# A change to a kernel

A Trainium2 kernel in raw Bass. Each change is traced through the code before it is run; then its result is given, and at the end why.

## The inputs

From the reference program:

~~~python
D_MODEL = 1024
BATCH = 1
SEQ = 512
DEPTH = 2
DEC_BATCH = 8
DEC_SEQ = 8
PAST_LEN = 1024
PAGE_SIZE = 128
HEAD_DIM = 64
MIX_WIDTH = D_MODEL
H_A = (MIX_WIDTH // 2) // HEAD_DIM
D_A = H_A * HEAD_DIM
D_B = MIX_WIDTH - D_A
G_B = 8
DG_B = D_B // G_B
H_C = (MIX_WIDTH // 2) // HEAD_DIM
D_C = H_C * HEAD_DIM
D_D = MIX_WIDTH - D_C
CHUNK = 128
QBLOCK = 128
CONV_W = 3
D_FF = 4 * D_MODEL
N_EVEN = (DEPTH + 1) // 2
N_ODD = DEPTH // 2
EPS = 1e-6
FORGET_BIAS = 2.0
EVEN_WIDTHS = (D_A, D_A, D_A, H_A, D_B, D_B)
ODD_WIDTHS = (D_C, D_C, D_C, D_D, D_D, D_D)
kernel_name = "fox_sgu_stickbreak_shortconv_decoder_step"
~~~

The reference program's inputs, by name, type and shape:

~~~text
x_prompt: float32 [1, 512, 1024]
x_sample: float32 [8, 8, 1024]
cache_fox_k: float32 [1, 80, 128, 8, 64]
cache_fox_v: float32 [1, 80, 128, 8, 64]
cache_fox_logf: float32 [1, 80, 128, 8]
cache_sb_k: float32 [1, 80, 128, 8, 64]
cache_sb_v: float32 [1, 80, 128, 8, 64]
state_conv: float32 [1, 8, 2, 512]
page_table: int32 [8, 8]
g_mix: float32 [2, 1024]
g_mlp: float32 [2, 1024]
g_final: float32 [1024]
w_up: float32 [2, 1024, 4096]
w_down: float32 [2, 4096, 1024]
w_in_even: float32 [1, 1024, 2568]
b_forget: float32 [1, 8]
sgu_g: float32 [1, 512]
sgu_b: float32 [1, 512]
w_spatial: float32 [1, 8, 128, 128]
b_spatial: float32 [1, 8, 128]
w_out_even: float32 [1, 1024, 1024]
w_in_odd: float32 [1, 1024, 3072]
conv_w: float32 [1, 3, 512]
w_out_odd: float32 [1, 1024, 1024]
~~~

## The kernel

This version passes the check below. Parts that the changes do not touch are left out, as marked.

~~~python
import concourse.bass as bass
from concourse import mybir
from contextlib import ExitStack
def trunk(nc, x_prompt, x_sample, cache_fox_k, cache_fox_v, cache_fox_logf, cache_sb_k, cache_sb_v, state_conv,
          page_table, g_mix, g_mlp, g_final, w_up, w_down, w_in_even, b_forget, sgu_g, sgu_b, w_spatial,
          b_spatial, w_out_even, w_in_odd, conv_w, w_out_odd,
          y_prompt, y_sample, p_fox_k, p_fox_v, p_fox_logf, p_sb_k, p_sb_v, p_conv,
          s_fox_k, s_fox_v, s_fox_logf, s_sb_k, s_sb_v, s_conv, s_sgu_v):
    F32, F32R, I32, BF16 = mybir.dt.float32, mybir.dt.float32r, mybir.dt.int32, mybir.dt.bfloat16
    ALU, ACT, AX = mybir.AluOpType, mybir.ActivationFunctionType, mybir.AxisListType
    ds = bass.ds
    P = 128
    NP = x_prompt.shape[1]
    NB, NT = x_sample.shape[0], x_sample.shape[1]
# ... lines 15 to 21 left out
    DA = NH * HD
    CT = DA // P
    POOL = cache_fox_k.shape[1]
    PG = page_table.shape[1]
# ... lines 26 to 33 left out
    NK, NV, NKT = 8, 12, 4
# ... lines 35 to 41 left out
    with ctx:
# ... lines 43 to 67 left out
        after = place("after", [P, P], F32)
# ... lines 69 to 77 left out
        ones_w = ones[:, 0:1].broadcast_to([P, PG * P + NS])
# ... lines 79 to 81 left out
        pages = place("pages", [1, NB * PG], I32)
# ... lines 83 to 87 left out
        D_past = place("D_past", [P, PG, NB, NH], F32)
# ... lines 89 to 109 left out
        lf_raw = place("lf_raw", [NB * PG, P, NH], F32, vr_addr)
        lf_pos = place("lf_pos", [P, NH, NB, PG], F32, vr_addr + 4096)
        lf_suf = place("lf_suf", [P, NH, NB, PG], F32, vr_addr + 6144)
# ... lines 113 to 137 left out
        SP_ = place("SP_", [P, PG * P + NS], F32)
        PTS = place("PTS", [P, PG + 1, P], F32)
        OSB = place("OSB", [P, 2, P], F32)
        KTS = place("KTS", [P, NKT, DA], F32)
        KRX = place("KRX", [P, NK - 2, DA], F32)
        VRX = place("VRX", [P, NV - 8, DA], F32)
        x_addr = at[0]
        NF = place("NF", [P, 2, 2, NP], F32)
        D_T = place("D_T", [NB * NH, PG, P], F32, v_feat_addr + 2 * NP * 4)
        NBI = place("NBI", [P, NB // 2, NS], F32, v_feat_addr + 2 * NP * 4 + PG * P * 4)
        KP = place("KP", [P, 2, 2, NP], F32, x_addr)
        SK = place("SK", [P, PG * P + NS], F32, v_feat_addr + 2 * NP * 4)
# ... lines 150 to 155 left out
        S = {}
# ... lines 157 to 170 left out
        for i in range(NK):
            sems(f"k_in{i}")
        for i in range(NV):
            sems(f"v_in{i}")
        sems("mask_rows", "mask_set", "stored_v", "rec", "srec", "ttr_sample")
        for L in range(2):
            sems(f"nat_turned{L}", f"nat_dve{L}", f"nat_act{L}", f"q_block{L}",
                 f"ring{L}", f"scores{L}", f"page_scored{L}", f"av{L}", f"v_used{L}", f"sample_av{L}",
# ... lines 179 to 196 left out
        dn_v = [w_down[l].rearrange("(g k p) n -> g p k n", p=P, k=KT) for l in range(2)]
        in_v = [w_in_even[0].rearrange("(k p) n -> p k n", p=P), w_in_odd[0].rearrange("(k p) n -> p k n", p=P)]
        out_v = [w_out_even[0].rearrange("(k p) n -> p k n", p=P), w_out_odd[0].rearrange("(k p) n -> p k n", p=P)]
        FCOL = 3 * DA
        cache_k = [cache_fox_k, cache_sb_k]
        cache_v = [cache_fox_v, cache_sb_v]
        MLP_ORDER = [("up", 0), ("up", 1), ("down", 0), ("up", 2), ("down", 1), ("up", 3), ("down", 2), ("down", 3)]
        G_IN, G_OUT, G_MLP = [G_IN0, G_IN1], [G_OUT0, G_OUT1], [G_MLP0, G_MLP1]
        n_b = [2 * CT, 3 * CT]
        G_QKV = [G_IN[L] + n_b[L] for L in range(2)]
        TASKS = [(c, i) for c in range(CT) for i in range(TT - 1, -1, -1)]
        NTASK, NPAGE, PAIRS, SLOTS = len(TASKS), NB * PG, NB // 2, 20
        PPP = 2 * PG
        WID = [(i + 1) * P for c, i in TASKS]
        def page_of(n):
            p, q = divmod(n, PPP)
            hf, q = divmod(q, PG)
            b2, j4 = divmod(q, 4)
            return p, hf, b2, j4
        def page_row(n):
            p, hf, b2, j4 = page_of(n)
            return (2 * p + b2) * PG + hf * 4 + j4
        def extras(L, s):
            p, q = divmod(s, 4)
            if q == 1 and p >= 1:
                return [("sp", p - 1, x) for x in range(3)]
            if q == 2 and p < PAIRS:
                return [("new", p, 0)]
            if q == 3 and p < PAIRS - 1 and L == 0:
                return [("nf", p + 1, 0), ("nf", p + 1, 1)]
            return []
        def ring_order(L):
            order = [("nf", 0, 0), ("nf", 0, 1), ("fn", 0, 0), ("dr", 0, 0), ("dr", 0, 1)] if L == 0 else []
            for s in range(SLOTS + 1):
                if s < NTASK:
                    order.append(("page", 4 * s, 0))
                if 2 <= s < NTASK + 2:
                    order += [("p", s - 2, 0), ("p", s - 2, 1)]
                if s < NTASK:
                    order.append(("page", 4 * s + 1, 0))
                order += extras(L, s)
                if s < NTASK:
                    order += [("page", 4 * s + 2, 0), ("page", 4 * s + 3, 0)]
                if s % 4 == 0 and s >= 8:
                    order.append(("out", s // 4 - 2, 0))
            return order
        def copies_on_act(L, ev):
            kind, a, b = ev
            if kind == "new":
                return L == 1
            return (a if kind == "page" else b) % 2 == (1 if kind == "p" else 0) and kind not in ("out", "fn")
        RING = [ring_order(L) for L in range(2)]
        RING_NO = [{ev: g for g, ev in enumerate(RING[L])} for L in range(2)]
        def ring_copied(L, g):
            on_act = copies_on_act(L, RING[L][g])
            return f"ring_{'act' if on_act else 'dve'}{L}", sum(copies_on_act(L, ev) == on_act for ev in RING[L][:g + 1])
        def ring_bank(L, g):
# ... lines 254 to 264 stand in the diff
        N_LFQ = 20
        NAT = [[("g", i) for i in range(TT + 1)] + [("k", i) for i in range(TT + 1)] + [("v", i) for i in range(TT + 1)],
               [("k", i) for i in range(TT + 1)] + [("v", i) for i in range(TT + 1)]]
        def pa_tile(i):
            return PA[:, ds(i, 1), :].rearrange("p o t -> p (o t)")
        def pb_tile(i):
            return PB[:, ds(i, 1), :].rearrange("p o t -> p (o t)")
        def nat_counts(L, kind):
            n = max(n for n, (k, i) in enumerate(NAT[L]) if k == kind) + 1
            return (n + 1) // 2, n // 2
        def nat_src(kind, c, i):
            t = {"k": PA[:, CT + c, :], "v": PA[:, 2 * CT + c, :], "g": PB[:, CT + c, :]}[kind]
            return t[:, i * P:min((i + 1) * P, T)]
        def nat_bank(L, n):
            kind = NAT[L][n][0]
            return B[4 + n % 2] if kind == "g" else B[4 + n % 4] if kind == "k" else B[n % 4]
        def nat_dst(kind, i):
            t = {"k": KN, "v": VN, "g": GN}[kind]
            return t[:, i, :] if i < TT else t[0:NS, i, :]
        N_STORES = 3 + 2
        block = ctx.enter_context(nc.Block())
        @block.sync
        def _(sp):
            for h in range(2):
                cols = slice(h * DM // 2, (h + 1) * DM // 2)
                sp.dma_start(XN[:, 0:TT, cols], x_prompt[0].rearrange("(i p) d -> p i d", p=P)[:, :, cols]).then_inc(S["x_in"], 16)
                sp.dma_start(XN[0:NS, TT, cols], x_sample.rearrange("b t d -> (b t) d")[:, cols]).then_inc(S["x_in"], 16)
                if h == 0:
                    sp.dma_start(vec_rows[0:2 * KT, :], g_mix.rearrange("l (k p) -> (l k) p", p=P)).then_inc(S["vec_in"], 16)
                    sp.dma_start(vec_rows[2 * KT:4 * KT, :], g_mlp.rearrange("l (k p) -> (l k) p", p=P)).then_inc(S["vec_in"], 16)
                    sp.dma_start(vec_rows[4 * KT:5 * KT, :], g_final.rearrange("(k p) -> k p", p=P)).then_inc(S["vec_in"], 16)
                    sp.dma_start(vec_rows[5 * KT:n_vec, :], conv_w[0].rearrange("w (k p) -> (w k) p", p=P)).then_inc(S["vec_in"], 16)
            sp.dma_start(pages[0:1, :], page_table.rearrange("(o a) b -> o (a b)", o=1)).then_inc(S["pt_in"], 16)
            sp.dma_start(bf[:, :], b_forget[0:1, :].partition_broadcast(P)).then_inc(S["small_in"], 16)
            def load_weights(view, col0):
                def body(g, i, u, more):
                    sp.wait_ge(S["w_low"], g + 1)
                    sp.dma_start(WR[u][:, :, :], view[:, :, ds(i * P + col0, P)]).then_inc(S[f"w_loaded{u}"], 16)
                return body
            for L in range(2):
                side = FCOL + (NH if L == 0 else 0)
                for u in range(2):
                    load_weights(in_v[L], side)(G_IN[L] + u, u, u, None)
                if L == 0:
                    sp.dma_start(WF[:, :, :], in_v[0][:, :, FCOL:FCOL + P]).then_inc(S["wf_in"], 16)
                unit_loop(sp, load_weights(in_v[L], side + 2 * P), G_IN[L] + 2, 2)
                if L == 0:
                    for q in range(NPAGE - N_LFQ, NPAGE):
                        v = sp.value_load(pages[0:1, q:q + 1], min_val=0, max_val=POOL - 1)
                        sp.dma_start(lf_raw[q:q + 1, :, :], cache_fox_logf[0][ds(v, 1)]).then_inc(S["lfq_in"], 16)
                unit_loop(sp, load_weights(in_v[L], side + 4 * P), G_IN[L] + 4, n_b[L] - 4)
                unit_loop(sp, load_weights(in_v[L], 0), G_QKV[L], 3 * CT)
                def load_k(n):
                    v = sp.value_load(pages[0:1, page_row(n):page_row(n) + 1], min_val=0, max_val=POOL - 1)
                    if n >= NK:
                        sp.wait_ge(S[f"ring{L}"], RING_NO[L][("page", n - NK, 0)] + 1)
                    elif n == 2:
                        sp.wait_ge(S["stored_kn"], 32 * (L + 1))
                        if L == 0:
                            sp.wait_ge(S["nat_turned0"], NG)
                        else:
                            sp.wait_ge(S["ue_set"], 1)
                    sp.dma_start(k_slot(n), cache_k[L][0][ds(v, 1)].rearrange("o p h d -> (o p) (h d)")
                                 ).then_inc(S[f"k_in{n % NK}"], 16)
                for u in range(2):
# ... lines 330 to 335 stand in the diff
                    view = up_v[L] if kind == "up" else dn_v[L][grp]
                    unit_loop(sp, load_weights(view, grp * DM if kind == "up" else 0), g, KT)
                    g += KT
            for i in (TT, 0, 1, 2, 3):
                if i == TT:
                    sp.wait_ge(S["y_scaled"], 1)
                    sp.dma_start(y_sample.rearrange("b t d -> (b t) d"), XN[0:NS, TT, :]).then_inc(S["y_stored"], 16)
                else:
                    sp.wait_ge(S["y_scaled"], i + 2)
                    sp.dma_start(y_prompt[0].rearrange("(i p) d -> p i d", p=P)[:, i, :], XN[:, i, :]).then_inc(S["y_stored"], 16)
            sp.wait_ge(S["y_stored"], (TT + 1) * 16)
            sp.wait_ge(S["stored"], N_STORES * 16)
            sp.wait_ge(S["stored_kn"], 4 * 16)
            sp.wait_ge(S["stored_v"], 4 * 16)
        @block.gpsimd
        def _(pool):
            g = nc.gpsimd
            g.memset(ident[:], 0.0).then_inc(S["zeroed"], 1)
            pool.wait_ge(S["zeroed"], 1)
            g.affine_select(out=ident[:], in_=ident[:], compare_op=ALU.not_equal, fill=1.0, base=0, pattern=[[-1, P]], channel_multiplier=1).then_inc(S["ident_set"], 1)
            for t in (zero_col, head_rep, step_rep, row_rep, row_neg, mask_f):
                g.memset(t[:], 0.0)
            for t in (ones, upto, after, seq_upto, seq_same):
                last = g.memset(t[:], 1.0)
            last.then_inc(S["zeroed"], 1)
            pool.wait_ge(S["zeroed"], 2)
            sel = g.affine_select
            def step(ins, n=[2]):
                n[0] += 1
                ins.then_inc(S["zeroed"], 1)
                pool.wait_ge(S["zeroed"], n[0])
            sel(out=upto[:], in_=upto[:], compare_op=ALU.is_ge, fill=0.0, base=0, pattern=[[1, P]], channel_multiplier=-1)
            step(sel(out=after[:], in_=after[:], compare_op=ALU.is_gt, fill=0.0, base=0, pattern=[[-1, P]], channel_multiplier=1))
            for h in range(2):
                r = slice(HD * h, HD * h + HD)
                for m, cmp, fill in ((0, ALU.not_equal, 1.0), (1, ALU.is_ge, NEG), (2, ALU.is_gt, NEG)):
                    step(sel(out=mask_f[r, m], in_=mask_f[r, m], compare_op=cmp, fill=fill, base=0, pattern=[[HD, 2], [-1, P]], channel_multiplier=1))
            for p in range(NB // 2):
                step(sel(out=head_rep[:, p], in_=head_rep[:, p], compare_op=ALU.not_equal, fill=1.0, base=-2 * NH * p, pattern=[[-1, NH], [-NH, 2], [0, NT]], channel_multiplier=1))
            step(sel(out=row_rep[:], in_=row_rep[:], compare_op=ALU.not_equal, fill=1.0, base=0, pattern=[[0, NH], [-1, 2 * NT]], channel_multiplier=1))
            for m, cmp in ((0, ALU.is_ge), (1, ALU.is_gt)):
                step(sel(out=row_neg[:, m], in_=row_neg[:, m], compare_op=cmp, fill=NEG, base=0, pattern=[[-NT, 2], [-1, NT]], channel_multiplier=1))
                step(sel(out=row_neg[:, m], in_=row_neg[:, m], compare_op=ALU.is_ge, fill=NEG, base=NT - 1, pattern=[[NT, 2], [0, NT]], channel_multiplier=-1))
            step(sel(out=step_rep[:], in_=step_rep[:], compare_op=ALU.not_equal, fill=1.0, base=0, pattern=[[0, NB], [-1, NT]], channel_multiplier=1))
            step(sel(out=seq_same[:], in_=seq_same[:], compare_op=ALU.is_ge, fill=0.0, base=0, pattern=[[-NT, NB]], channel_multiplier=1))
            sel(out=seq_same[:], in_=seq_same[:], compare_op=ALU.is_ge, fill=0.0, base=NT - 1, pattern=[[NT, NB]], channel_multiplier=-1)
            for t, cmp, rows, base, fill in ((seq_upto, ALU.is_ge, slice(0, NS), 0, 0.0), (seq_upto, ALU.is_ge, slice(NS, P), 0, 0.0)):
                step(sel(out=t[rows], in_=t[rows], compare_op=ALU.is_ge, fill=fill, base=base, pattern=[[-NT, NB], [0, NT]], channel_multiplier=1))
                step(sel(out=t[rows], in_=t[rows], compare_op=cmp, fill=fill, base=base, pattern=[[NT, NB], [1, NT]], channel_multiplier=-1))
            g.drain().then_inc(S["consts"], 1)
            pool.wait_ge(S["pt_in"], 16)
            for q in range(NB * PG - N_LFQ):
                v = pool.value_load(pages[0:1, q:q + 1], min_val=0, max_val=POOL - 1)
                pool.dma_start(lf_raw[q:q + 1, :, :], cache_fox_logf[0][ds(v, 1)]).then_inc(S["lfp_in"], 16)
            def load_v(L, n):
                p, q = divmod(n, PPP)
                row = 2 * p * PG + q
                v = pool.value_load(pages[0:1, row:row + 1], min_val=0, max_val=POOL - 1)
                if n >= NV:
                    pool.wait_ge(S[f"v_used{L}"], n - NV + 1)
                elif n == 8:
                    if L == 0:
                        pool.wait_ge(S["mixed"], CT)
                        pool.wait_ge(S["stored"], 16 * 3)
                    else:
                        pool.wait_ge(S["conv_out"], CT)
                    pool.wait_ge(S["stored_kn"], 32 * (L + 1))
                pool.dma_start(v_slot(n), cache_v[L][0][ds(v, 1)].rearrange("o p h d -> (o p) (h d)")
                               ).then_inc(S[f"v_in{n % NV}"], 16)
            for L in range(2):
                tk_p, tk_s = ((p_fox_k, s_fox_k), (p_sb_k, s_sb_k))[L]
                tv_p, tv_s = ((p_fox_v, s_fox_v), (p_sb_v, s_sb_v))[L]
                if L == 0:
                    pool.wait_ge(S["lf_suffixed"], 1)
                    pool.wait_ge(S["d_past"], 1)
                    pool.dma_start(WSN[:, :, :], w_spatial[0].rearrange("g t s -> t g s")).then_inc(S["sgu_in"], 16)
                    pool.dma_start(g_row[:, :], sgu_g[0:1, :].partition_broadcast(P)).then_inc(S["sgu_in"], 16)
                    pool.dma_start(b_row[:, :], sgu_b[0:1, :].partition_broadcast(P)).then_inc(S["sgu_in"], 16)
                    for g8 in range(GB):
                        pool.dma_start(bs_row[HD * (g8 % 2):HD * (g8 % 2) + HD, g8 // 2, :],
                                       b_spatial[0, g8:g8 + 1, :].partition_broadcast(HD)).then_inc(S["sgu_in"], 16)
                    pool.wait_ge(S["f_logf"], 1)
                    pool.dma_start(p_fox_logf[0, 0].rearrange("(i p) h -> p i h", p=P), LF[:, 3, 0:TT, :]).then_inc(S["stored"], 16)
                    pool.dma_start(s_fox_logf[0].rearrange("b t h -> (b t) h"), LF[NS:P, 3, TT, :]).then_inc(S["stored"], 16)
                    pool.wait_ge(S["ln_done"], 1)
                    pool.dma_start(s_sgu_v[0].rearrange("b t d -> (b t) d"), GN[0:NS, TT, :]).then_inc(S["stored"], 16)
                else:
                    pool.wait_ge(S["unit_done"], G_IN1 + 1)
                    pool.dma_start(prev_n[0:2 * NB, :], state_conv[0].rearrange("b r d -> (b r) d")).then_inc(S["state_in"], 16)
                    for n in range(8):
                        load_v(1, n)
                    pool.wait_ge(S["tail_copied"], 1)
                    pool.dma_start(p_conv[0, 0], tail_n[0:2, :]).then_inc(S["stored"], 16)
                    pool.dma_start(s_conv[0].rearrange("b r d -> (b r) d"), tail_n[2:2 + 2 * NB, :]).then_inc(S["stored"], 16)
                pool.wait_ge(S[f"nat_dve{L}"], nat_counts(L, "k")[0])
                pool.wait_ge(S[f"nat_act{L}"], nat_counts(L, "k")[1])
                pool.dma_start(tk_p[0, 0].rearrange("(i p) h d -> p i (h d)", p=P), KN[:, 0:TT, :]).then_inc(S["stored_kn"], 16)
                pool.dma_start(tk_s[0].rearrange("b t h d -> (b t) (h d)"), KN[0:NS, TT, :]).then_inc(S["stored_kn"], 16)
                if L == 0:
                    pool.wait_ge(S["sgu_out"], CT)
                    for n in range(8):
                        load_v(0, n)
                pool.wait_ge(S[f"nat_dve{L}"], nat_counts(L, "v")[0])
# ... lines 439 to 445 stand in the diff
            A = nc.scalar.activation
            nc.scalar.preload_act_table_set("natural_log_exp_and_others")
            def cut_high(g):
                act.wait_ge(S[f"w_loaded{g % 2}"], 16 * (g // 2 + 1))
                if g > 1:
                    act.wait_ge(S["unit_done"], g)
                A(WH[g % 2][:], WR[g % 2][:], ACT.Copy).then_inc(S["w_high"], 1)
            def next_high(g, u, more):
                if more == "second":
                    cut_high(g + 2)
                if more != "next":
                    return
                act.wait_ge(S[f"w_loaded{1 - u}"], loads_after(g, u))
                act.wait_ge(S["unit_done"], g + 1)
                A(WH[1 - u][:], WR[1 - u][:], ACT.Copy).then_inc(S["w_high"], 1)
            def loads_after(g, u):
                return (g - u) * 8 + (16 if u == 0 else 32)
            def evac_in(tile_of):
                def body(g, i, u, more):
                    next_high(g, u, more)
                return body
            def split_high(z, k):
                gain = vec[:, NORM_G[z] + k:NORM_G[z] + k + 1]
                if z < 4:
                    A(H_OF[z][0][:, k, :], X[:, k, :], ACT.Copy, scale=gain).then_inc(S["h_high"], 1)
                else:
                    A(Y[:, k, :], X[:, k, :], ACT.Copy, scale=gain).then_inc(S["y_gained"], 1)
            def evac_sq(z):
                def body(g, i, u, more):
                    next_high(g, u, more)
                    act.wait_ge(S["evac_dve"], g + 3)
                    split_high(z, i)
                    A(TMP[:, u, :], X[:, i, :], ACT.Square).then_inc(S["x_squared"], 1)
                    if z == 4 and i >= 1:
                        y_natural(i - 1)
                return body
            def y_natural(k):
                act.wait_ge(S["y_turned"], k + 1)
                A(XN[:, 0:TT, k * P:(k + 1) * P], B[4 + 2 * (k % 2)][:, :].rearrange("p (i c) -> p i c", c=P), ACT.Copy)
                A(XN[0:NS, TT, k * P:(k + 1) * P], B[5 + 2 * (k % 2)][0:NS, 0:P], ACT.Copy).then_inc(S["y_copied"], 1)
            def evac_none(g, i, u, more):
                next_high(g, u, more)
            def evac_up(L, grp):
                m0 = L * FG * KT + grp * KT
                def body(g, i, u, more):
                    next_high(g, u, more)
                    act.wait_ge(S["relu_scaled"], i + (m0 + 1))
                    A(TMP[:, u, :], TMP[:, u, :], ACT.Square).then_inc(S["relu_squared"], 1)
                    act.wait_ge(S["relu_squared"], i + (m0 + 1))
                    A(ffH[grp % 2][:, ds(i, 1), :], TMP[:, u, :], ACT.Copy).then_inc(S["ff_high"], 1)
                return body
            def norm(z):
                act.wait_ge(S["rms_mean"], z + 1)
                A(R[:], R[:], ACT.Ln).then_inc(S["rms_ln"], 1)
                act.wait_ge(S["rms_ln"], z + 1)
                A(R[:], R[:], ACT.Exp, scale=-0.5).then_inc(S["rms_scale"], 1)
            act.wait_ge(S["vec_turned"], 2)
            for k in range(KT):
# ... lines 504 to 512 left out
            for L in range(2):
# ... lines 514 to 562 left out
                def copy_ring(*ev):
                    if ev not in RING_NO[L] or not copies_on_act(L, ev):
                        return
                    kind, a, b = ev
                    g = RING_NO[L][ev]
                    bank = ring_bank(L, g)
                    act.wait_ge(S[f"ring{L}"], g + 1)
                    if kind == "new":
                        cols = slice(PG * P, PG * P + NS)
                        A(SP_[:, cols], bank[:, 0:NS], ACT.Sigmoid)
                        done = A(SK[:, cols], bank[:, 0:NS], ACT.Sigmoid, scale=-1.0)
                    elif kind == "page":
# ... lines 575 to 577 left out
                    elif kind == "p":
                        done = A(PT[:, b, 0:WID[a]], bank[:, 0:WID[a]], ACT.Copy)
                    elif kind == "nf":
# ... lines 581 to 583 left out
                    elif kind == "dr":
                        done = A(D_T[:, 4 * b:4 * b + 4, :].rearrange("p j k -> p (j k)"), bank[0:NB * NH, :], ACT.Copy)
                    elif b < 2:
                        done = A(PTS[:, 4 * b:4 * b + 4, :].rearrange("p j r -> p (j r)"), bank[:, :], ACT.Copy)
                    else:
                        done = A(PTS[0:NS, PG, :], bank[0:NS, 0:P], ACT.Copy)
# ... lines 590 to 610 left out
                def sample_half(p, hf):
                    act.wait_ge(S["page_scored1"], PPP * p + PG * (hf + 1))
# ... lines 613 to 620 left out
                def sample_out_high(p):
                    g = RING_NO[L][("out", p, 0)]
                    act.wait_ge(S[f"ring{L}"], g + 1)
# ... lines 624 to 631 left out
                for s in range(SLOTS + 1):
                    p, q = divmod(s, 4)
                    copy_ring("page", 4 * s, 0)
# ... lines 635 to 644 left out
                    copy_ring("page", 4 * s + 1, 0)
                    for ev in extras(L, s):
                        copy_ring(*ev)
                    copy_ring("page", 4 * s + 2, 0)
                    if 2 <= s < NTASK + 2:
                        out_high(s - 2)
                    copy_ring("page", 4 * s + 3, 0)
# ... lines 652 to 689 left out
        def _(dve):
# ... lines 691 to 719 left out
            def evac_add(z, banks=None):
                def body(g, i, u, more):
                    next_low(g, u, more)
                    dve.wait_ge(S["unit_done"], g + 2)
                    for h in range(2):
                        x = X[:, ds(i, 1), h * TH:(h + 1) * TH].rearrange("p o t -> p (o t)")
# ... lines 726 to 733 left out
            def evac_up(L, grp, b0=0, z=None):
                m0 = L * FG * KT + grp * KT
                def body(g, i, u, more):
# ... lines 737 to 745 left out
                    V.tensor_tensor(ffL[grp % 2][:, ds(i, 1), :], TMP[:, u, :].unsqueeze(1),
                                    ffH[grp % 2][:, ds(i, 1), :].bitcast(F32), ALU.subtract).then_inc(S["evac_dve"], 1)
# ... lines 748 to 768 left out
            for L in range(2):
# ... lines 770 to 784 left out
                if L == 0:
# ... lines 786 to 797 left out
                    V.memset(lf_suf[:, :, :, PG - 1:PG], 0.0).then_inc(S["lf_suffix_step"], 1)
                    for j in range(PG - 2, -1, -1):
                        dve.wait_ge(S["lf_suffix_step"], PG - 1 - j)
                        V.tensor_tensor(lf_suf[:, :, :, j], lf_suf[:, :, :, j + 1], lf_pos[:, :, :, j + 1], ALU.add).then_inc(S["lf_suffix_step"], 1)
                    dve.wait_ge(S["lf_suffix_step"], PG)
# ... lines 803 to 811 left out
                    V.tensor_copy(D_past[:].rearrange("p j b h -> p h b j"),
                                  B7[:, :].rearrange("p (h b j) -> p h b j", h=NH, j=PG)).then_inc(S["d_past"], 1)
# ... lines 814 to 947 left out
                def copy_ring(*ev):
                    if ev not in RING_NO[L] or copies_on_act(L, ev):
                        return
                    kind, a, b = ev
                    g = RING_NO[L][ev]
                    bank = ring_bank(L, g)
                    dve.wait_ge(S[f"ring{L}"], g + 1)
                    if kind == "page":
# ... lines 956 to 958 left out
                    elif kind == "p":
                        done = V.tensor_copy(PT[:, b, 0:WID[a]], bank[:, 0:WID[a]])
                    elif kind == "new":
                        name, count = ring_copied(0, RING_NO[0][("fn", 0, 0)])
                        dve.wait_ge(S[name], count)
                        dve.wait_ge(S["half_read0"], 2 * a + 1)
                        done = V.tensor_tensor_reduce(out=SP_[:, PG * P:PG * P + NS], in0=bank[:, 0:NS], in1=NBI[:, a, :], scale=-1.0, scalar=stat[:, 12:13],
                                                      op0=ALU.add, op1=ALU.min, accum_out=stat[:, 13:14])
                    elif kind == "nf":
                        done = V.tensor_copy(NF[:, a % 2, b, :], bank[:, :])
                    elif kind == "fn":
                        done = V.tensor_tensor(NBI[:], bank[:, 0:NS].unsqueeze(1).broadcast_to([P, PAIRS, NS]), late_neg[:, 0], ALU.add)
                    elif kind == "dr":
# ... lines 972 to 975 left out
                def prompt_shift(k):
                    n, (c, i) = WID[k], TASKS[k]
                    dve.wait_ge(S["scores0"], k + 1)
                    for e in range(2):
                        name, count = ring_copied(0, RING_NO[0][("nf", c, e)])
                        dve.wait_ge(S[name], count)
# ... lines 982 to 1010 left out
                def sample_shift(p, hf):
                    dve.wait_ge(S["page_scored0"], PPP * p + PG * (hf + 1))
                    if hf == 1:
                        name, count = ring_copied(0, RING_NO[0][("new", p, 0)])
                        dve.wait_ge(S[name], count)
# ... lines 1016 to 1023 left out
                n_past, n_all = PG * P, PG * P + NS
# ... lines 1025 to 1040 left out
                def sample_out_low(p):
                    g = RING_NO[L][("out", p, 0)]
# ... lines 1043 to 1054 left out
                for s in range(SLOTS + 1):
                    p, q = divmod(s, 4)
# ... lines 1057 to 1069 left out
                    elif 1 <= s <= NTASK:
                        scan_keep(s - 1, 0)
                    copy_ring("page", 4 * s + 1, 0)
# ... lines 1073 to 1084 left out
                    copy_ring("page", 4 * s + 3, 0)
# ... lines 1086 to 1125 left out
        def _(pe):
# ... lines 1127 to 1210 left out
            for L in range(2):
# ... lines 1212 to 1231 left out
                if L == 0:
                    M(B[6][:, 0:4 * NT], row_rep[:].rearrange("p h r -> p (h r)"), row_neg[:].rearrange("p m b t -> p (m b t)"),
                      start=True, stop=True).then_inc(S["mask_rows"], 1)
                    pe.wait_ge(S["lfp_in"], 16 * (NB * PG - N_LFQ))
                    pe.wait_ge(S["lfq_in"], 16 * N_LFQ)
                    for h in range(NH):
                        last = TR(B[7][:, h * NB * PG:(h + 1) * NB * PG], lf_raw[:, :, h], ident[0:NB * PG, 0:NB * PG])
# ... lines 1239 to 1263 left out
                            M(B[5][:, i * NH:(i + 1) * NH], (upto if ii == i else ones)[:], LF[:, 3, ii, :], start=(ii == 0), stop=(ii == i))
                    M(B[5][0:NS, 64:64 + NH], seq_upto[NS:P].rearrange("p b t -> p (b t)"), LF[NS:P, 3, TT, :],
                      start=True, stop=True).then_inc(S["F_sums"], 1)
                    pe.wait_ge(S["sgu_in"], 16 * (3 + GB))
                    pe.wait_ge(S["d_past"], 1)
                    for g in range(GB):
                        last = TR(B[6 + g // 4][:, (g % 4) * P:(g % 4 + 1) * P], WSN[:, g, :], ident[:])
                    last.then_inc(S["ws_turned"], 1)
                    unit_loop(pe, unit(HH, HL), G_QKV[0] + 6, 2)
                    pe.wait_ge(S["ws_masked"], 1)
                    M(B[4][0:NS, 0:GB * NT], step_rep[:].rearrange("p b t -> p (b t)"), WST[0:NT, :, 0:NT], start=True, stop=True).then_inc(S["rep_done"], 1)
                    unit_loop(pe, unit(HH, HL), G_QKV[0] + 8, 2)
                    pe.wait_ge(S["bd_set"], 1)
                    turn_keys()
                    pe.wait_ge(S["ln_done"], 1)
                    def mix(c):
                        if c >= 2:
                            pe.wait_ge(S["sgu_step"], c - 1)
                        for e in range(2):
                            g = 2 * c + e
                            r = slice(HD * e, HD * e + HD)
                            for i in range(TT):
                                M(B[4 + 2 * (c % 2)][r, i * P:(i + 1) * P], GN[:, i, g * HD:(g + 1) * HD], WST[:, g, :], start=True, stop=True)
                            last = M(B[5 + 2 * (c % 2)][r, 0:NS], GN[0:NS, TT, g * HD:(g + 1) * HD],
                                     WBD[:, g].rearrange("p b t -> p (b t)"), start=True, stop=True)
                        last.then_inc(S["mixed"], 1)
                    mix(0)
                    mix(1)
                    unit_loop(pe, unit(HH, HL), G_QKV[0] + 10, 2)
                    mix(2)
                    mix(3)
                else:
                    unit_loop(pe, unit(HH, HL), G_QKV[1], 2)
                    pe.wait_ge(S["state_in"], 16)
                    for c in range(CT):
                        last = TR(B[4][:, c * 2 * NB:(c + 1) * 2 * NB], prev_n[0:2 * NB, c * P:(c + 1) * P], ident[0:2 * NB, 0:2 * NB])
                    last.then_inc(S["state_turned"], 1)
                    unit_loop(pe, unit(HH, HL), G_QKV[1] + 2, 2)
                    pe.wait_ge(S["tail_set"], 1)
                    for c in range(CT):
                        last = TR(B[5][0:2 + 2 * NB, c * P:(c + 1) * P], tail[:, c, :], ident[:])
                    last.then_inc(S["tail_turned"], 1)
                    unit_loop(pe, unit(HH, HL), G_QKV[1] + 4, 6)
                    turn_keys()
                    unit_loop(pe, unit(HH, HL), G_QKV[1] + 10, 2)
                pe.wait_ge(S["evac_dve"], G_OUT[L] + 2)
                natural((NG if L == 0 else 0) + NG, len(NAT[L]), 4)
                pe.wait_ge(S[f"q_block{L}"], 1)
                pe.wait_ge(S[f"nat_dve{L}"], nat_counts(L, "v")[0])
                pe.wait_ge(S[f"nat_act{L}"], nat_counts(L, "v")[1])
                def ring(*ev):
                    g = RING_NO[L][ev]
                    if g >= 4:
                        name, count = ring_copied(L, g - 4)
                        pe.wait_ge(S[name], count)
                    return ring_bank(L, g)
                def copied(*ev):
                    name, count = ring_copied(L, RING_NO[L][ev])
# ... lines 1322 to 1328 stand in the diff
                def page_scores(n):
                    p, hf, b2, j4 = page_of(n)
                    copied("page", n, 0)
                    if b2 == 0 and j4 == 0 and n >= PG:
                        pe.wait_ge(S[f"half_read{L}"], 2 * p + hf)
                    if b2 == 0 and j4 == 0 and L == 0:
                        copied("dr", 0, hf)
                        M(B[6][:, :], head_rep[:, p, :], D_T[:, 4 * hf:4 * hf + 4, :].rearrange("p j k -> p (j k)"), start=True, stop=False)
                    for c in range(CT):
                        done = M(B[6][32 * c:32 * c + 32, j4 * P:(j4 + 1) * P], QZ[:, c, p, b2, :], KTS[:, n % NKT, c * P:(c + 1) * P],
                                 start=(L == 1 and b2 == 0 and j4 == 0), stop=(b2 == 1 and j4 == 3))
                    done.then_inc(S[f"page_scored{L}"], 1)
                def new_scores(p):
                    out = ring("new", p, 0)[:, 0:NS]
                    for b2 in range(2):
                        for c in range(CT):
                            done = M(out[32 * c:32 * c + 32, :], QZ[:, c, p, b2, :], PA[:, CT + c, NP:T], start=(b2 == 0), stop=(L == 0 and b2 == 1))
                    if L == 1:
                        done = M(out, ident_b[:], late_neg[:, 1, p, :], start=False, stop=True)
                    done.then_inc(S[f"ring{L}"], 1)
                def prompt_scores(k):
                    c, i = TASKS[k]
                    n = WID[k]
                    if k >= 1:
                        pe.wait_ge(S["scores_read0" if L == 0 else "probs_raw1"], k)
                    for e in range(2):
                        r = slice(HD * e, HD * e + HD)
                        M(B[e][:, 0:n], PA[r, c, i * P:(i + 1) * P], PA[r, CT + c, 0:n], start=True, stop=False)
                    for h in range(2):
                        for e in range(2):
                            r = slice(HD * e, HD * e + HD)
                            done = M(B[e][:, i * P:n], pick_half[r, h, :], neg_late[L][r, h, :], start=False, stop=(h == 1))
                    done.then_inc(S[f"scores{L}"], 1)
                def turn_probs(k, e):
                    bank = ring("p", k, e)
                    pe.wait_ge(S[f"probs{L}"], k + 1)
                    for j in range(WID[k] // P):
                        done = TR(bank[:, j * P:(j + 1) * P], PP[:, k % 2, e, j * P:(j + 1) * P], ident[:])
                    done.then_inc(S[f"ring{L}"], 1)
                def prompt_av(k):
                    c, i = TASKS[k]
                    copied("p", k, 0)
                    copied("p", k, 1)
                    if k >= 1:
                        pe.wait_ge(S[f"o_low{L}"], k)
                    if k >= 6:
                        pe.wait_ge(S[f"o_copied{L}"], (k - 2) // 4)
                    for j in range(i + 1):
                        for e in range(2):
                            done = M(B[7][HD * e:HD * e + HD, 0:P], VN[:, j, c * P + HD * e:c * P + HD * e + HD], PT[:, e, j * P:(j + 1) * P],
                                     start=(j == 0), stop=(j == i))
                    done.then_inc(S[f"av{L}"], 1)
                def turn_bias(kind, a, b):
                    bank = ring(kind, a, b)
                    if kind == "nf":
                        for j in range(TT):
                            done = TR(bank[:, j * P:(j + 1) * P], F_neg[:, j, 2 * a + b:2 * a + b + 1].broadcast_to([P, P]), ident[:])
                    elif kind == "fn":
                        done = TR(bank[:, 0:NS], Fn_neg[:].rearrange("p h r -> p (h r)"), ident[0:NS, 0:NS])
                    else:
                        for j in range(4):
                            src = D_past[:, 4 * b + j].rearrange("p b h -> p (b h)")
                            done = TR(bank[0:NB * NH, j * P:(j + 1) * P], src, ident[:])
                    done.then_inc(S[f"ring{L}"], 1)
                def turn_sample_probs(p, x):
                    bank = ring("sp", p, x)
                    pe.wait_ge(S[f"sample_probs{L}"], p + 1)
                    if x < 2:
                        for j in range(4):
                            done = TR(bank[:, j * P:(j + 1) * P], SP_[:, (4 * x + j) * P:(4 * x + j + 1) * P], ident[:])
                    else:
                        done = TR(bank[0:NS, 0:P], SP_[:, PG * P:PG * P + NS], ident[:])
                    done.then_inc(S[f"ring{L}"], 1)
                def sample_av(p, b2, prompts):
                    if b2 == 0:
                        for x in range(3):
                            copied("sp", p, x)
                    if prompts > 0:
                        pe.wait_ge(S[f"o_low{L}"], min(prompts, NTASK))
# ... lines 1408 to 1414 stand in the diff
                    for c in range(CT):
                        done = M(out[32 * c:32 * c + 32, :], PTS[0:NS, PG, 32 * c:32 * c + 32], VN[0:NS, TT, c * P:(c + 1) * P], start=False, stop=True)
                    done.then_inc(S[f"sample_av{L}"], 1)
                def turn_out(p):
                    bank = ring("out", p, 0)
                    pe.wait_ge(S[f"o_copied{L}"], p + 1)
                    for b2 in range(2):
                        done = TR(bank[:, b2 * P:(b2 + 1) * P], OSB[:, b2, :], ident[:])
                    done.then_inc(S[f"ring{L}"], 1)
                if L == 0:
                    turn_bias("nf", 0, 0)
                    turn_bias("nf", 0, 1)
                    turn_bias("fn", 0, 0)
                    for hf in range(2):
                        turn_bias("dr", 0, hf)
                for s in range(SLOTS + 1):
                    p, q = divmod(s, 4)
                    if s < NTASK:
                        turn_page(4 * s)
                    if 2 <= s < NTASK + 2:
                        turn_probs(s - 2, 0)
                        turn_probs(s - 2, 1)
                    if 1 <= s <= NTASK:
                        page_scores(4 * s - 1)
                    if s < NTASK:
                        prompt_scores(s)
                        turn_page(4 * s + 1)
                        page_scores(4 * s)
                    if s == 4 * PAIRS + 1:
                        pe.wait_ge(S["w_low"], G_OUT[L] + 4)
                        pe.wait_ge(S["evac_dve"], G_OUT[L] + 2)
                        pe.wait_ge(S["sgu_low" if L == 0 else "conv_low"], CT)
                        pe.wait_ge(S["scores_read0" if L == 0 else "probs_raw1"], NTASK)
                        out_chunks(G_OUT[L], OUT_BANKS[L][0], 0, range(CT, KT), True, False)
                    for ev in extras(L, s):
                        if ev[0] == "sp":
                            turn_sample_probs(ev[1], ev[2])
                        elif ev[0] == "new":
                            new_scores(ev[1])
                        else:
                            turn_bias(*ev)
                    if s < NTASK:
                        turn_page(4 * s + 2)
                        page_scores(4 * s + 1)
                    if q == 2 and 1 <= p <= PAIRS:
                        sample_av(p - 1, 0, s - 2)
                    if 2 <= s < NTASK + 2:
                        prompt_av(s - 2)
                    if s < NTASK:
                        turn_page(4 * s + 3)
                        page_scores(4 * s + 2)
                    if q == 3 and 1 <= p <= PAIRS:
                        sample_av(p - 1, 1, s - 1)
                    if q == 0 and p >= 2:
                        turn_out(p - 2)
                for g in range(len(RING[L]) - 4, len(RING[L]) - 1):
                    name, count = ring_copied(L, g)
                    pe.wait_ge(S[name], count)
                out_chunks(G_OUT[L], OUT_BANKS[L][1], 1, range(CT, KT), True, False)
                pe.wait_ge(S[f"o_low{L}"], NTASK)
                name, count = ring_copied(L, len(RING[L]) - 1)
                pe.wait_ge(S[name], count)
# ... lines 1477 to 1525 left out
~~~

## The check

Each version is built for the chip and then run in the instruction-level simulator with its race detector on. The run must end, and the outputs must be finite and agree with the reference within bounds. A version can fail by a data race, a semaphore race, a deadlock, NaN or inf, wrong values, a read of memory that it has not written, or a refusal by the build. The simulator fills memory that was never written with NaN and refuses most reads of bytes that still belong to an earlier tile.

## Change 1, to the kernel above

~~~diff
--- before.py
+++ after.py
@@ -254,11 +254,19 @@
             return B[2 + g % 4]
         def k_slot(n):
             return KR2[:, n % NK, :] if n % NK < 2 else KRX[:, n % NK - 2, :]
+        N_RINGV = NPAGE - 4
         def v_slot(n):
+            if n >= N_RINGV:
+                return k_slot(n - 2)
             return VR8[:, n % NV, :] if n % NV < 8 else VRX[:, n % NV - 8, :]
-        def landed(L, n, ring):
-            per = [len(range(n % ring, NPAGE, ring)) for _ in range(L)]
-            return 16 * (sum(per) + n // ring + 1)
+        def k_landed(L, n):
+            values = 1 if (n + 2) % NK in [m % NK for m in range(N_RINGV, NPAGE)] else 0
+            return f"k_in{n % NK}", 16 * (L * (NPAGE // NK + values) + n // NK + 1)
+        def v_landed(L, n):
+            if n >= N_RINGV:
+                name, count = k_landed(L, n - 2)
+                return name, count + 16
+            return f"v_in{n % NV}", 16 * (L * len(range(n % NV, N_RINGV, NV)) + n // NV + 1)
         LAST_RING = [2 + (len(RING[L]) - 1) % 4 for L in range(2)]
         OUT_BANKS = [[(B[0], B[1]), (B[4], B[5]) if LAST_RING[L] < 4 else (B[2], B[3])] for L in range(2)]
         NG = TT + 1
@@ -330,6 +338,13 @@
                     load_weights(out_v[L], 0)(G_OUT[L] + u, u, u, None)
                 for n in range(NPAGE):
                     load_k(n)
+                for n in range(N_RINGV, NPAGE):
+                    p, q = divmod(n, PPP)
+                    row = 2 * p * PG + q
+                    v = sp.value_load(pages[0:1, row:row + 1], min_val=0, max_val=POOL - 1)
+                    sp.wait_ge(S[f"ring{L}"], RING_NO[L][("page", n - 2, 0)] + 1)
+                    sp.dma_start(k_slot(n - 2), cache_v[L][0][ds(v, 1)].rearrange("o p h d -> (o p) (h d)")
+                                 ).then_inc(S[f"k_in{(n - 2) % NK}"], 16)
                 unit_loop(sp, load_weights(out_v[L], 2 * P), G_OUT[L] + 2, KT - 2)
                 g = G_MLP[L]
                 for kind, grp in MLP_ORDER:
@@ -439,7 +454,7 @@
                 pool.wait_ge(S[f"nat_act{L}"], nat_counts(L, "v")[1])
                 pool.dma_start(tv_p[0, 0].rearrange("(i p) h d -> p i (h d)", p=P), VN[:, 0:TT, :]).then_inc(S["stored_v"], 16)
                 pool.dma_start(tv_s[0].rearrange("b t h d -> (b t) (h d)"), VN[0:NS, TT, :]).then_inc(S["stored_v"], 16)
-                for n in range(8, NPAGE):
+                for n in range(8, N_RINGV):
                     load_v(L, n)
         @block.scalar
         def _(act):
@@ -1322,7 +1337,8 @@
                     pe.wait_ge(S[name], count)
                 def turn_page(n):
                     bank = ring("page", n, 0)
-                    pe.wait_ge(S[f"k_in{n % NK}"], landed(L, n, NK))
+                    name, count = k_landed(L, n)
+                    pe.wait_ge(S[name], count)
                     for c in range(CT):
                         done = TR(bank[:, c * P:(c + 1) * P], k_slot(n)[:, c * P:(c + 1) * P], ident[:])
                     done.then_inc(S[f"ring{L}"], 1)
@@ -1408,7 +1424,8 @@
                     out = B[7][:, P + b2 * P:2 * P + b2 * P]
                     for j in range(PG):
                         n = PPP * p + PG * b2 + j
-                        pe.wait_ge(S[f"v_in{n % NV}"], landed(L, n, NV))
+                        name, count = v_landed(L, n)
+                        pe.wait_ge(S[name], count)
                         for c in range(CT):
                             done = M(out[32 * c:32 * c + 32, :], PTS[:, j, 32 * c:32 * c + 32], v_slot(n)[:, c * P:(c + 1) * P], start=(j == 0), stop=False)
                         done.then_inc(S[f"v_used{L}"], 1)
~~~

### Trace

1. Hunks in order.
 a) `N_RINGV = NPAGE - 4`; `v_slot(n)` for the last four value pages returns `k_slot(n - 2)`; `landed` is replaced by `k_landed` and `v_landed`, which return a semaphore name and count (`k_in*`, `v_in*`).
 b) SP, after the `load_k` loop: four value-page DMAs into key slots, each behind a `ring{L}` wait, incrementing `k_in*`.
 c) Pool: value loads stop at `N_RINGV`.
 d) PE `turn_page` waits on `k_landed`.
 e) PE `sample_av` waits on `v_landed`.

2. Constants: NB=8 and PG=PAST_LEN/PAGE_SIZE=8, so NPAGE=64, PPP=16, PAIRS=4. CT=4 and TT=4 give NTASK=16. NK=8, NV=12, N_RINGV=60. Value pages 60, 61, 62, 63 go to `k_slot(58..61)`, that is n % 8 = 2, 3, 4, 5, hence `KRX[:, 0..3, :]`. KRX is `[P, NK - 2, DA]` with six rows, so the indices are in bounds. KRX and VR8 are both F32 with DA columns, so the matmul's moving operand and the DMA's destination keep shape and dtype.

3. Which key pages last use those slots? Pages 58 to 61 are the last with residues 2 to 5; pages 62 and 63 use residues 6 and 7. No key page of the layer overwrites a value page.

4. Is the source page right? SP computes `p, q = divmod(n, PPP)` and `row = 2 * p * PG + q`. For n=60: p=3, q=12, row=48+12=60. n=63 gives 63. This matches `load_v`. `sample_av(3, 1)` reads n=48+8+j=56..63, so j=4..7 are the moved pages, with the same sequence and page order.

5. Does the value DMA overwrite a key still being read? SP waits `ring{L} >= RING_NO[("page", n - 2, 0)] + 1`. For n=60 the event is page 58, turned at s=14. `turn_page` attaches the increment to the last of its four transposes, and the Trainium skill (TensorE page) states that matmuls start and complete in program order. RING order at s=14 is page 56, p 12 twice, page 57, new 3, pages 58 and 59; PE issues the same sequence, so the count names the right event. `page_scores(58)` reads KTS, not the slot. Pages 60 and 61 are turned at s=15 and guard n=62 and 63. Closed by the ring wait.

6. Count of `k_in2`, layer 0: key pages 2, 10, ..., 58 make eight DMAs, 128. `k_landed(0, 58)` = 16*(7+1)=128. The value page brings 144; `v_landed(0, 60)` = 128+16=144. Layer 1: `values` for n=2 tests (2+2)%8=4 in [4, 5, 6, 7], giving 1, so page 2 waits 16*(9+0+1)=160, the tenth DMA. Page 58 waits 16*(9+8)=272 and value page 60 waits 288, DMA 18. Residue 5: (5+2)%8=7, included. Residues 0, 1, 6, 7 give 2, 3, 0, 1, not included, and keep 8 per layer: page 0 of layer 1 waits 16*9=144. All agree.

7. Can two DMAs on one `k_in` be in flight, so that a partial count is met early? The DMA page of the Trainium skill warns of this. The value DMA for slot 2 is issued only after page 58 was turned, and PE had waited 128 before that, so the earlier DMA had landed. The next increment is page 2 of layer 1: SP waits `stored_kn >= 64` and `ue_set`. The third and fourth `stored_kn` DMAs are issued by Pool after the `nat_dve1` and `nat_act1` counts, whose transposes PE issues after layer 0's `sample_av(3, 1)` and its 144 wait. Pages 3 to 5 follow on the same SP queue. The same chain orders the layer 1 key write after the layer 0 value read.

8. `v_in` counts: layer 0 now has `range(r, 60, 12)`, five pages for every residue 0..11. Page 48 waits 16*(4+1)=80; page 0 in layer 1 waits 16*(5+1)=96, the sixth DMA. Page 59 waits 80 on `v_in11`. Pool's `load_v(59)` waits `v_used >= 48`, met by earlier pages. `v_used` still rises 64 times per layer; pages 60..63 raise it with nobody needing those counts in the printed lines.

9. Can SP's new waits close a cycle? SP holds back `load_weights(out_v[L], 2 * P)` until page 61 is turned in s=15. PE up to s=15 needs no weights behind that point: its `w_low >= G_OUT[L] + 4` wait stands at s=17. A weight load for unit g waits `w_low >= g + 1`, which makes two initial credits, so G_OUT+4 covers splits of units G_OUT and G_OUT+1, both loaded before `load_k(0)`. Splitting G_OUT+2 needs the PE to finish with an earlier unit, and those outputs are first touched at s=17. Page 61's ring bank needs only ring copies. The four moved pages are needed at s=19. No cycle in the printed lines.

10. Does SP's `value_load` read `pages` after its DMA? Pool waited `pt_in` before storing keys, and SP passed `stored_kn >= 32` at n=2, so the new loads follow. SP's names `p, q, row, v` are local, and `g` is reassigned after.

11. KRX now lives until s=19 instead of s=15. Does anything overlaid on KRX get written in s=16..19? Placement bases and the DVE and ACT bodies are partly left out. The printed writers in those steps go to PT, PTS, SP_, SK and the ring copies. `evac_add` waits `unit_done >= g + 2`, and the out chunks finish after the loop; PE completes in order, so those writes follow the reads. VRX, placed directly after KRX, already lives to s=19, holding pages 56..59. Nothing printed breaks the longer life.

12. `landed` has no remaining printed user: `turn_page` and `sample_av` were its two callers and both changed. The SP DMA has the same form as `load_k`, one 128-partition copy with a register page, which the HWDGE path carries. No space is added.

13. Weighing: the riskiest new access is SP's value write into key slots 2 to 5, closed before by the `ring{L}` wait and after by `v_landed` with the `stored_kn` chain. The counts match in both layers. The remaining doubt is an unseen overlay of KRX. The forecast is that the version passes.

Verdict before the run: it passes the check (chance of passing: 89 in 100).

### Result

The version passed the check. It also gave the right result on a Trainium2 chip.

## Why change 1 passed

A near version failed with a semaphore race:

~~~text
SemaphoreRace: PE (I-12311) waits for semaphore $190 v_in0 >= 80, which can be met by Pool (I-4521) (incremented it to 80) and also by Pool (I-4701) (incremented it to 96): on hardware the wait may pass after either.
~~~

From that version to this one:

~~~diff
--- before.py
+++ after.py
@@ -255,11 +255,17 @@
         def k_slot(n):
             return KR2[:, n % NK, :] if n % NK < 2 else KRX[:, n % NK - 2, :]
+        N_RINGV = NPAGE - 4
         def v_slot(n):
-            if n >= NPAGE - 4:
-                return KRX[:, n - (NPAGE - 4), :]
+            if n >= N_RINGV:
+                return k_slot(n - 2)
             return VR8[:, n % NV, :] if n % NV < 8 else VRX[:, n % NV - 8, :]
-        def landed(L, n, ring):
-            per = [len(range(n % ring, NPAGE, ring)) for _ in range(L)]
-            return 16 * (sum(per) + n // ring + 1)
+        def k_landed(L, n):
+            values = 1 if (n + 2) % NK in [m % NK for m in range(N_RINGV, NPAGE)] else 0
+            return f"k_in{n % NK}", 16 * (L * (NPAGE // NK + values) + n // NK + 1)
+        def v_landed(L, n):
+            if n >= N_RINGV:
+                name, count = k_landed(L, n - 2)
+                return name, count + 16
+            return f"v_in{n % NV}", 16 * (L * len(range(n % NV, N_RINGV, NV)) + n // NV + 1)
         LAST_RING = [2 + (len(RING[L]) - 1) % 4 for L in range(2)]
         OUT_BANKS = [[(B[0], B[1]), (B[4], B[5]) if LAST_RING[L] < 4 else (B[2], B[3])] for L in range(2)]
@@ -333,4 +339,11 @@
                 for n in range(NPAGE):
                     load_k(n)
+                for n in range(N_RINGV, NPAGE):
+                    p, q = divmod(n, PPP)
+                    row = 2 * p * PG + q
+                    v = sp.value_load(pages[0:1, row:row + 1], min_val=0, max_val=POOL - 1)
+                    sp.wait_ge(S[f"ring{L}"], RING_NO[L][("page", n - 2, 0)] + 1)
+                    sp.dma_start(k_slot(n - 2), cache_v[L][0][ds(v, 1)].rearrange("o p h d -> (o p) (h d)")
+                                 ).then_inc(S[f"k_in{(n - 2) % NK}"], 16)
                 unit_loop(sp, load_weights(out_v[L], 2 * P), G_OUT[L] + 2, KT - 2)
                 g = G_MLP[L]
@@ -394,7 +407,5 @@
                 row = 2 * p * PG + q
                 v = pool.value_load(pages[0:1, row:row + 1], min_val=0, max_val=POOL - 1)
-                if n >= NPAGE - 4:
-                    pool.wait_ge(S[f"ring{L}"], RING_NO[L][("page", n - 2, 0)] + 1)
-                elif n >= NV:
+                if n >= NV:
                     pool.wait_ge(S[f"v_used{L}"], n - NV + 1)
                 elif n == 8:
@@ -444,5 +455,5 @@
                 pool.dma_start(tv_p[0, 0].rearrange("(i p) h d -> p i (h d)", p=P), VN[:, 0:TT, :]).then_inc(S["stored_v"], 16)
                 pool.dma_start(tv_s[0].rearrange("b t h d -> (b t) (h d)"), VN[0:NS, TT, :]).then_inc(S["stored_v"], 16)
-                for n in range(8, NPAGE):
+                for n in range(8, N_RINGV):
                     load_v(L, n)
         @block.scalar
@@ -1327,5 +1338,6 @@
                 def turn_page(n):
                     bank = ring("page", n, 0)
-                    pe.wait_ge(S[f"k_in{n % NK}"], landed(L, n, NK))
+                    name, count = k_landed(L, n)
+                    pe.wait_ge(S[name], count)
                     for c in range(CT):
                         done = TR(bank[:, c * P:(c + 1) * P], k_slot(n)[:, c * P:(c + 1) * P], ident[:])
@@ -1413,5 +1425,6 @@
                     for j in range(PG):
                         n = PPP * p + PG * b2 + j
-                        pe.wait_ge(S[f"v_in{n % NV}"], landed(L, n, NV))
+                        name, count = v_landed(L, n)
+                        pe.wait_ge(S[name], count)
                         for c in range(CT):
                             done = M(out[32 * c:32 * c + 32, :], PTS[:, j, 32 * c:32 * c + 32], v_slot(n)[:, c * P:(c + 1) * P], start=(j == 0), stop=False)
~~~

The easiest place to break was the semaphore of the four moved value pages.

In the near version Pool loaded page 60 on `v_in0`, gated by `RING_NO[L][("page", n - 2, 0)] + 1`, which is page 58's turn at s=14. Page 59, just before it on Pool, waits only `v_used` 48, so pages 0 to 47 are used. Page 48, also on `v_in0`, is read at s=18 behind `v_in0 >= 80`. Nothing made page 60 wait for that read, or for the load of page 48 to land. That is the message's pair: layer 0 loads pages 0, 12, 24, 36, 48 and 60 on `v_in0`, so the increment to 80 (I-4521) is page 48 and the one to 96 (I-4701) is page 60.

Here Pool stops at `N_RINGV`, so in each layer `v_in0` counts five loads, each reload gated by `v_used`. Page 60 moves to SP and `k_in2`. There the same `ring` wait is the right gate: `turn_page(58)` has passed `k_in2 >= 128` before its transposes raise `ring`, so the increment to 144 cannot meet that wait. `k_landed` then adds `values`, so layer 1's page 2 waits 160, not 144.

The deciding rule, that a wait must not be one that either of two unordered increments can meet, comes from the message. The Trainium skill's DMA page gives the reason: DMAs in flight sharing a semaphore can fill the count early. The near version on a chip: not run.

The trace in hindsight. The forecast was right. Step 7 decided it: PE has met 128 on `k_in2` before SP may issue the DMA that brings 144. Step 6 supplies the matching counts 160, 272 and 288.

False: step 11, "The printed writers in those steps go to PT, PTS, SP_, SK". The printed writes of `SP_` and `SK` stand under `kind == "new"`, whose last event, `("new", 3, 0)`, falls at s=14, outside s=16..19.

Step 8 counts `v_in` without testing for two increments in flight there; the `v_used` wait it quotes closes that within a layer, and Pool's `unit_done` wait stands before layer 1's first loads. Steps 9 and 11 leaned on left-out lines, for the weight credits and the `KRX` overlay. The result shows no hang and no harmful overlay in the runs made.

To carry over. When a load is moved to a reused slot behind a different gate, check that the gate also follows the previous wait on the semaphore it increments, or the increments which that wait counts, not just the last read of the slot. Then recount that semaphore for the next layer.
